# A change to a kernel

A Trainium2 kernel in raw Bass. Each change is traced through the code before it is run; then its result is given, and at the end why.

## The inputs

From the reference program:

~~~python
D_MODEL = 1024
BATCH = 1
SEQ = 256
DEPTH = 2
N_MIXERS = 2
N_LAYERS_A = (DEPTH + 1) // 2
N_LAYERS_B = DEPTH // 2
FOX_HEADS = 16
FOX_HEAD_DIM = D_MODEL // FOX_HEADS
Q_BLOCK = 128
FOX_IN = 4 * D_MODEL + FOX_HEADS
RET_HEADS = 4
RET_QK_DIM = D_MODEL // RET_HEADS
RET_V_DIM = 2 * D_MODEL // RET_HEADS
RET_CHUNK = 128
RET_IN = 2 * RET_HEADS * RET_QK_DIM + 2 * RET_HEADS * RET_V_DIM
N_GROUPS = 4
EXPERTS_PER_GROUP = 8
N_EXPERTS = N_GROUPS * EXPERTS_PER_GROUP
TOP_K = 2
EXPERT_FF = D_MODEL // 2
MOE_BLOCK = 128
EPS = 1e-6
NEG_INF = -1e30
ROPE_BASE = 10000.0
F32 = jnp.float32
CTX_LEN = 256
GRID_W = 64
MLSTM_HEADS = 4
MLSTM_HEAD_DIM = D_MODEL // 8
MLSTM_WIDTH = MLSTM_HEADS * MLSTM_HEAD_DIM
MLSTM_CHUNK = 128
FORGET_BIAS = 4.0
SGU_GROUPS = 4
SGU_WIDTH = D_MODEL // 4
SGU_CHUNK = 128
CONV_WIDTH = D_MODEL // 4
CONV_K = 31
MIX_WIDTH = MLSTM_WIDTH + SGU_WIDTH + CONV_WIDTH
FFN_HIDDEN = int(math.ceil(8 * D_MODEL / 3 / 256)) * 256
Q_OFF = 0
def setup_inputs(seed=0):
    out = dict(first_inputs(seed))
    for name, value in second_inputs(seed + 1).items():
        if name != "x":
            out[name + "_2"] = value
    return out
def setup_inputs(seed=0):
    import zlib
    import numpy as np
    out = dict(_drawn_inputs(seed))
    spreads = {}
    factors = {'ret_gn_gain': 4.829,
     'norm_mix': 3.15,
     'router_group_b': 5.827,
     'router_expert_b': 5.181,
     'norm1_g_2': 5.398,
     'mlstm_g_2': 39.253,
     'sgu_ln_g_2': 8.0,
     'sgu_ln_b_2': 8.0,
     'sgu_b_2': 8.0,
     'conv_b_2': 8.0,
     'conv_ln_g_2': 50.571,
     'conv_ln_b_2': 42.326,
     'norm2_g_2': 6.537,
     'final_g_2': 8.921}
    for name, (base, spread) in spreads.items():
        noise = np.random.default_rng([zlib.crc32(name.encode()), seed]).standard_normal(out[name].shape)
        drawn = base * np.exp(spread * noise) if base else spread * noise
        out[name] = __import__('jax').numpy.asarray(drawn.astype(out[name].dtype))
    for name, factor in factors.items():
        out[name] = (out[name] * factor).astype(out[name].dtype)
    return out
~~~

## The kernel

This version passes the check below. Parts that the changes do not touch are left out, as marked.

~~~python
import contextlib
from contextlib import ExitStack
import numpy as np
import concourse.bass as bass
from concourse import mybir
F32 = mybir.dt.float32
I32 = mybir.dt.int32
F32R = mybir.dt.float32r
ALU = mybir.AluOpType
ACT = mybir.ActivationFunctionType
AX = mybir.AxisListType
MUL, ADD, SUB, MAX, MIN = ALU.mult, ALU.add, ALU.subtract, ALU.max, ALU.min
P = 128
DM = 1024
KC = DM // P
T = 256
# ... lines 17 to 51 left out
    def up(self, key, by=1):
        self.n += by
        assert not self.final or self.value[key] == self.n, (key, self.n)
        assert self.final or key not in self.value, key
        self.value[key] = self.n
        return self.sem, by
    def at(self, key):
        return self.sem, (self.value[key] if self.final else 1)
class Turns:
    def __init__(self, items, kept):
        self.items, self.at, self.spot, self.past, self.gone = items, 0, {}, {}, {}
# ... lines 63 to 66 left out
        self.at, self.now = 0, [None] * len(self.items)
    def next(self, key):
        while self.at in self.held:
            self.at = (self.at + 1) % len(self.items)
        i = self.at
        self.at = (i + 1) % len(self.items)
# ... lines 73 to 77 left out
    def hold(self, key):
        self.held.add(self.spot[key])
    def release(self, key):
        self.held.discard(self.spot[key])
    def free(self, key, *events):
        self.gone.setdefault(key, [])
        self.gone[key] += [v for v in events if v not in self.gone[key]]
# ... lines 85 to 89 left out
    def then_inc(self, *_):
        return self
# ... lines 92 to 102 left out
def build(nc, A):
    ctx = ExitStack()
    with ctx:
# ... lines 106 to 139 left out
        eps, ones, ident = V("eps"), V("ones"), V("ident")
# ... lines 141 to 144 left out
        hi, lo, acc = sig("w_high"), sig("w_low"), sig("gemm_sum")
        ev_a, ev_v = sig("gemm_out_act"), sig("gemm_out_dve")
# ... lines 147 to 152 left out
        gm_v, gw_p = sig("mod_gain"), sig("norm_weight")
# ... lines 154 to 156 left out
        def events_wait(e, events):
            for s, k in events:
                e.wait_ge(*s.at(k))
# ... lines 160 to 202 left out
            def free(self, key, *events):
                self.gone[key] = list(events)
# ... lines 205 to 236 left out
            def hold(self, key):
                pass
            release = hold
            def free(self, key, *events):
                self.gone[key] = list(events)
# ... lines 242 to 272 left out
        class Gemm:
# ... lines 274 to 295 left out
            def out(self, j, o, u):
                return (self.name, j, o, u)
# ... lines 298 to 320 left out
            def act_high(self, act, upto):
                while self.made[0] < min(upto, len(self.items)):
                    it = self.items[self.made[0]]
                    self.made[0] += 1
                    self.pairs.next(it["key"])
                    src = self.source(it)
                    act.wait_ge(*self.ring.ready(it["load"]))
                    for s, k in self.opened if self.opened is not None and not it["at"] else self.pairs.freed(it["key"]):
                        act.wait_ge(*s.at(k))
                    act.activation(self.split_parts(it)[0].bitcast(F32R), src, ACT.Copy).then_inc(*hi.up(it["key"]))
                if self.after and upto > len(self.items):
                    self.after.act_high(act, upto - len(self.items))
# ... lines 333 to 339 left out
                    dve.tensor_tensor(low.bitcast(F32R), src, high, SUB).then_inc(*lo.up(it["key"]))
# ... lines 341 to 397 left out
            def evict(self, e, which, ev, it):
                jb = it["jb"]
                if not it["end"] or which not in jb["evac"]:
                    return
                for u in it["outs"]:
                    key = self.out(it["j"], it["o"], u)
                    ps = self.bk[key][0:min(P, it["n"]), 0:jb["outs"]] if jb["moving"] else self.bk[key][:, 0:it["n"]]
                    e.wait_ge(*acc.at((it["key"], u if self.bk is banks else it["outs"][-1])))
                    inst = jb["evac"][which](e, it["o"] // P + u if jb["moving"] else u, it["o"], it["n"], ps)
                    inst.then_inc(*ev.up(key))
                    self.bk.free(key, (ev, key))
# ... lines 409 to 432 left out
            def dve(self, dve):
                ahead = len(self.pairs.items)
# ... lines 435 to 438 left out
        def job(W, K, N, x, outs, xw, moving=True, bias=None, wide=512, back=False, **evac):
            return dict(back=back, W=W, K=K, N=N, x=x, outs=outs, xw=xw, moving=moving, bias=bias, wide=wide, evac=evac)
# ... lines 441 to 446 left out
        class Blocks:
            halved = True
            def __init__(self, W, first=0):
                self.W, self.first = W, first
            def part(self, g, kn, o, n):
                b, w = self.first + o // 256, min(n, 256)
                k = slice(g * w, (g + kn) * w)
                return self.W[b, :, k] if n <= 256 else self.W[b:b + 2, :, k]
# ... lines 455 to 459 left out
        class Norm:
# ... lines 461 to 474 left out
            def order(self):
# ... lines 476 to 504 left out
            def split_dve(self, dve, between=None, part=None):
                first, end = part or (0, len(self.pieces))
# ... lines 507 to 633 left out
        def out_proj_turns(pe, g, early, at=None, then=None):
# ... lines 635 to 646 left out
        def out_proj_act(act, g, early, at=None, then=None):
# ... lines 648 to 665 left out
            def at(self, i):
                n, m = len(self.units), self.steps
                return range(min(n, -(-n * i // m)), min(n, -(-n * (i + 1) // m)))
# ... lines 669 to 764 left out
        o_h, o_l = sig("o_high"), sig("o_low")
        def fox():
            room = Room("fox", 6, None, [])
            qt, wf, wfh, wfl = room("qt", KC, T), room("wf", KC, P), room("wfh", KC, P), room("wfl", KC, P)
            xh, xl = room("xh", KC, T), room("xl", KC, T)
            pairs = pair_buffers(room, 5)
            H, dh = 16, 64
            W = A["fox_w_in"][0]
            tmp, xt, rs = room("tmp", KC, T), room("xt", KC, T), room("rs", T)
            kt, gt, v = room("kt", KC, T), room("gt", KC, T), room("v", 2, DM)
# ... lines 775 to 789 left out
            X = lambda k: (xh[:, k, :], xl[:, k, :])
# ... lines 791 to 803 left out
            in_done = [(ev_a, proj.out(3, 512, 3))]
# ... lines 805 to 809 left out
            N = len(batches)
            room.after = [(av_v, N - 1)]
            outp = Gemm("fox_out", room, [
# ... lines 813 to 1073 left out
        def moe(L, before, opened, early_name, x_ready, beside, places, dense, cut):
# ... lines 1075 to 1077 left out
            xt, tmp, rs, xn = room("xt", KC, T), room("tmp", KC, T), room("rs", T), room("xn", 2, DM)
# ... lines 1079 to 1111 left out
                def up(b, k):
                    ring.load(sp, quarter("up", b, k), room, Wu[b, k], 2, DM)
# ... lines 1114 to 1260 left out
                dve.tensor_tensor(hs[0:64, :], hs[0:64, :], pq[K("up", b)][64:128, 0:256], MUL).then_inc(*up_v.up(K(b)))
# ... lines 1262 to 1361 left out
            def rest(e, fs):
                onehot, prepare, scatter, up, across, down, back = fs
# ... lines 1364 to 1667 left out
        def ret(before, opened, x_ready):
            room = Room("ret", 5, before, opened)
            qt, kt = room("qt", 4, 2, T), room("kt", 4, 2, T)
# ... lines 1671 to 1674 left out
            xh, xl = gth[:, 0:KC, :], gtl[:, 0:KC, :]
            pairs = pair_buffers(room, 4)
            W = A["ret_w_in"][0]
            tmp, rs = room("tmp", KC, T), room("rs", T)
# ... lines 1679 to 1687 left out
            X = lambda k: (xh[:, k, :], xl[:, k, :])
# ... lines 1689 to 1699 left out
            outp = Gemm("ret_out", room, [
# ... lines 1701 to 1704 left out
            in_done = [(ev_a, proj.out(3, 1536, 3)), (rot, ("k", 6))]
# ... lines 1706 to 1743 left out
            def pe(pe):
                norm.sums(pe)
                for it in proj.pe(pe):
                    u, late = divmod(it["at"] - first, 2)
# ... lines 1748 to 1758 left out
                def out(n):
                    for _ in range(n):
                        next(turns)
# ... lines 1762 to 1830 left out
            def dve(dve):
# ... lines 1832 to 1846 left out
                def centre(h):
                    dve.wait_ge(*ev_a.at(proj.out(2, 512 * h, 1)))
# ... lines 1849 to 1854 left out
                for it in proj.dve(dve):
# ... lines 1856 to 1858 left out
                    for j, m, name in ((0, qt, "q"), (1, kt, "k")):
                        if it["at"] == proj.last[j, 512] + 1:
                            dve.wait_ge(*ev_a.at(proj.out(j, 512, 3)))
# ... lines 1862 to 1878 left out
                def var(h):
# ... lines 1880 to 1884 left out
                    dve.tensor_tensor(gt[:, hs, :], gt[:, hs, :], bc(rs, [P, 4, T], 1), MUL).then_inc(*rn_v.up(h))
                    dve.wait_ge(*o_h.at(("ret", h)))
                    dve.tensor_tensor(gtl[:, hs, :].bitcast(F32R), gt[:, hs, :], gth[:, hs, :], SUB).then_inc(*o_l.up(("ret", h)))
# ... lines 1888 to 1890 left out
                events_wait(dve, in_done)
# ... lines 1892 to 1895 left out
        gr_p, gr_a, gate_v, gate_a = sig("gate_row_mm"), sig("gate_row"), sig("gate_step"), sig("gate_act")
        conv_v, ln_p, ln_v, ln_a = sig("conv_step"), sig("conv_sum"), sig("conv_centred"), sig("conv_act")
        sgu_v, sgu_a, sgu_p = sig("sgu_step"), sig("sgu_root"), sig("sgu_mm")
        vone, bks_a, kn_p, kn_a, gt_p, gt_a = sig("v_ones"), sig("bk_scaled"), sig("k_turned"), sig("k_copied"), sig("gate_turned"), sig("gate_cols")
# ... lines 1900 to 1902 left out
        lastm_v = sig("last_m")
        hs_a, hs_v, hr_a, hn_v, yt_p, yt_a = sig("h_sq_act"), sig("h_sum"), sig("h_root"), sig("h_scaled"), sig("h_turned"), sig("y_out")
        ff_h, ff_l = sig("ffn_high"), sig("ffn_low")
        def take(pe, bk, key, whole=False):
            bank = bk.whole(key) if whole and bk is not banks else bk.next(key)
            for s, k in bk.freed(key):
                pe.wait_ge(*s.at(k))
            return bank
        def residual(L, g0, v):
            mod = mods[:, 128 * L:128 * L + 96].rearrange("p (c v) -> p c v", v=2)
            def ev(e, j, o, n, ps):
                z = xr[:, j, v * T:(v + 1) * T]
                return e.scalar_tensor_tensor(z, ps, mod[:, g0 + j, v:v + 1], z, MUL, ADD)
            return ev
# ... lines 1917 to 1927 left out
        def mixer(L, v, get, part, room, bk, opened, npairs, wide, rate, deep, early_in=None, x_ready=None, xx=None, rs=None, lender=None):
            K = lambda *k: (L, v, *k)
            states_only = v == 0 and L == 1
            name = f"mix{L}{v}"
            xs, cn, last = xr[:, :, v * T:(v + 1) * T], states[L], last_m[:, L:L + 1]
# ... lines 1933 to 1941 left out
            xh, xl = xx[:, :, 0, :], xx[:, :, 1, :]
            yt, rs, tm = get("yt", KC, T), get("rs", T) if rs is None else rs, get("tm", KC, T)
# ... lines 1944 to 1946 left out
            dts = [tf[:, 512 * i:512 * i + 512].rearrange("p (h t) -> p h t", h=4) for i in range(2)]
            if not states_only:
                lngb, wst = get("lngb", 2, 256), get("wst", 4, P)
            if lender:
                get("edge", 80)
            if not states_only:
                qt, on = get("qt", 4, T), get("on", 2, 512)
            kt, vn = get("kt", 4, T), get("vn", 2, 4, 129)
            if not states_only:
                st6, mv, sr = get("st6", 2, 6), get("mv", 2, 2), get("sr", 2)
            graw, g_in, g_f, bks = tm[:, 6, :], get("g_in", T), get("g_f", T), get("bks", 4)
            rB, rU, rM = get("gB", T), get("gU", T), get("gM", T)
            nw = get("nw", 2, 2, P)
            mod, cs = None, get("cs", KC, 32) if v else None
            gg, g2 = (get("gain", KC) for _ in range(2)) if v and not L else (None, None)
            if states_only:
                pairs, part2 = npairs, get
            else:
                st1, part1 = part()
# ... lines 1966 to 1968 left out
                st2, part2 = part()
            kn = part2("kn", 2, 4, P)
            if v:
# ... lines 1972 to 1977 stand in the diff
                qss, sts = [part2("qs", 4, P) for _ in range(deep)], [part2("mst", 4, P)]
                if deep > 1:
                    sts += [tf[:, z:z + 512].rearrange("p (h t) -> p h t", h=4) for z in (1024, 1536)]
                rd = part2("rd", 4)
                st2.close()
                if v:
                    pairs2 = pairs
                    st1.close()
                else:
                    st3, part3 = part()
# ... lines 1988 to 1994 stand in the diff
            bcv, bu, bq, bk_ = V("bc", 4 * L, 4), V("bu", 2 * L, 2), V("bq", 4 * L, 4), V("bk", 4 * L, 4)
            if v and not L:
                norm = TwoNorms(name, xs, T, yt, on[:, 0, 0:T], rM, V("norm_final"), g2, x_ready)
                norm.split_to(tm, xh, xl, [(0, T, lambda c: gg[:, c:c + 1], gains(L, 0, 0, v)[0][3])])
            else:
                norm = Norm(early_in or name, xs, T, yt, rs, x_ready or (lambda c: []), early=bool(early_in), bk=bk)
# ... lines 2001 to 2015 left out
            jobs = dict(
# ... lines 2017 to 2021 left out
                sgu_v=lambda: job(Blocks(W, 9), KC, 256, XN, (0, 1), norm.done, moving=False, wide=256, bias=R("bs", 256 * L, 256),
# ... lines 2023 to 2030 left out
            at_ = {n: i for i, n in enumerate(where)}
            last_o = 512 - wide
            ends = {n: proj.last[i, last_o if n in "qkvo" else 0] for i, n in enumerate(where)}
            end = len(proj.items) - 1
            in_done = [(ev_a, proj.out(at_[where[-1]], last_o, 1)), (gate_v, K(18)), (lastm_v, K())]
# ... lines 2036 to 2042 stand in the diff
            early = Early(f"ffn{L}{v}", xs, T, [ut[:, 0, :], ut[:, 1, :]], x_done) if v else None
            conv_ops, conv_end = 0 if states_only else 43 if v else 65, K("taps") if v else (K("conv"), 65)
            ln_at = (ends["gate"] + 3 + -(-(20 + conv_ops) // rate)) // 2 * 2 + 1
# ... lines 2046 to 2051 stand in the diff
                return [] if states_only else [w for w in range(2) if ln_at + 2 * w > end]
            def loads(e):
                if lender:
                    proj.loads(e, 0, NLANE)
                    events_wait(e, lender.opened)
# ... lines 2057 to 2077 left out
            def pool(pool):
                events_wait(pool, opened)
                if v and not L:
                    norm.weights(pool)
                if mod:
                    mod.setup_pool(pool)
# ... lines 2084 to 2089 stand in the diff
                pool.dma_start(wst, A["sgu_wt"][L]).then_inc(*sgu_in.up(K(2), 16))
            def gate_rows_pe(pe):
                pe.wait_ge(*ev_a.at(proj.out(0, 0, 0)))
                for j in range(2):
                    bank, sel = take(pe, bk, K("row", j)), V("gsel", 16 * j, 16)[0:16]
                    pe.matmul(bank[0:8, 0:T], sel[:, 0:8], graw[0:16, :], start=True, stop=False)
                    pe.matmul(bank[0:8, 0:T], sel[:, 8:16], graw[0:16, ::-1], start=False, stop=True).then_inc(*gr_p.up(K(j)))
            def conv_sum_pe(pe, which):
                bank = take(pe, bk, K("ln", which))
                pe.wait_ge(*(ln_a.at(K("sq")) if which else conv_v.at(conv_end)))
                z = cva if which else cvg
                for c in range(2):
                    n = pe.matmul(bank[:, 0:T], ones, z[:, c, :], start=c == 0, stop=c == 1)
                n.then_inc(*ln_p.up(K(which)))
            def sgu_pe(pe, cs):
                for c in cs:
# ... lines 2106 to 2110 left out
                    pe.wait_ge(*sgu_v.at(K("shift")))
# ... lines 2112 to 2117 left out
            def decay_pe(pe, i, hp):
                d, a = order[i]
                s, time = turned(d, a)
                bank = take(pe, bk, K("decay", i, hp), whole=True)
                for j in range(2):
                    n = pe.matmul(bank[:, 256 * j:256 * j + 256], picked(0, 8, 4 * d + 2 * hp + j),
                                  nw[0:40, s, :, time].bitcast(F32R), start=True, stop=True)
                n.then_inc(*pl_p.up(K(i, hp)))
            def score_pe(pe, i):
                d, a = order[i]
                if i in outs:
                    bank = take(pe, bk, K("mscore", i), whole=True)
                    bv = bank[:, :].rearrange("p (h t) -> p h t", h=4)
                    for h in range(4):
                        n = pe.matmul(bv[:, h, :], kt[:, h, a * P:(a + 1) * P], qt[:, h, a * P:(a + 1) * P], start=True, stop=True)
                    n.then_inc(*ms_p.up(K(i)))
            def num_pe(pe, i, hp):
                d, a = order[i]
# ... lines 2136 to 2141 stand in the diff
                    h = 2 * hp + j
                    pe.matmul(pv[:, j, :], st[:, h, :], vn[:, a, h, :], start=True, stop=False)
                    n = pe.matmul(pv[:, j, :], qs[:, h, :], cn[:, d, h, :], start=False, stop=True)
# ... lines 2145 to 2161 left out
            def pe(pe):
# ... lines 2163 to 2171 left out
                for it in proj.pe(pe):
# ... lines 2173 to 2179 left out
                        gate_rows_pe(pe)
                    if not states_only:
                        if v and at == sgu_at + sgu_lag:
# ... lines 2183 to 2212 stand in the diff
                            yield
                        score_pe(pe, i)
                        yield
                    for hp in range(2):
                        if i - lag in outs:
                            num_pe(pe, i - lag, hp)
# ... lines 2219 to 2227 left out
                if v:
                    turns = out_proj_turns(pe, outp, early, None if L else 5, lambda: mod.turn_pe(pe, 1, 1))
                    next(turns)
                    next(turns)
# ... lines 2232 to 2237 stand in the diff
                    for h in range(4):
                        n = pe.transpose(bank[:, h * P:(h + 1) * P], hn[:, a, h * P:(h + 1) * P], ident)
                    n.then_inc(*yt_p.up(K(a)))
                    yield
                yield
                if v:
# ... lines 2244 to 2249 stand in the diff
                    act.activation((g_f if j else g_in)[0:8, :], bk[K("row", j)][0:8, 0:T], ACT.Copy).then_inc(*gr_a.up(K(j)))
                    bk.free(K("row", j), (gr_a, K(j)))
            def gate_logs_act(act):
                B = rB[0:8, :]
                act.wait_ge(*gate_v.at(K(1)))
                act.activation(B, B, ACT.Exp, scale=-1.0).then_inc(*gate_a.up(K("exp")))
                act.wait_ge(*gate_a.at(K("exp")))
                act.activation(B, B, ACT.Ln, bias=ones[0:8, 0:1]).then_inc(*gate_a.up(K("ln")))
            def conv_ln_act(act, which):
                if not which:
                    act.wait_ge(*ln_v.at(K("centred")))
                    act.activation(cva, cvg, ACT.Square).then_inc(*ln_a.up(K("sq")))
                    return
# ... lines 2263 to 2268 stand in the diff
                    act.activation(yt[:, 6 + c, :], cvg[:, c, :], ACT.Silu, bias=lb_[:, c:c + 1], scale=lg_[:, c:c + 1]).then_inc(
                        *ln_a.up(K("silu", c)))
            def decay_act(act, i, hp):
                if hp == 0:
                    wb_t.next(K(i))
                    for s, k in wb_t.freed(K(i)):
                        act.wait_ge(*s.at(k))
                bv = bk[K("decay", i, hp)][:, :].rearrange("p (h c t) -> p h c t", h=2, c=2)
                act.wait_ge(*pl_p.at(K(i, hp)))
                act.activation(wb_t[K(i)][:, 2 * hp:2 * hp + 2, :], bv[:, :, 1, :], ACT.Exp).then_inc(*pl_a.up(K(i, hp)))
            def weight_act(act, i, hp):
                d, a = order[i]
                dt = dts[i % 2]
                act.wait_ge(*pl_v.at(K(i, hp)))
                if i < 2:
                    act.wait_ge(*gt_a.at(K(1, "u")))
                for h in (2 * hp, 2 * hp + 1):
# ... lines 2286 to 2291 stand in the diff
                    lender.given_back(act)
                norm.squares(act, 0)
# ... lines 2294 to 2308 left out
                act.activation(nw.rearrange("p a c t -> p (a c) t").bitcast(F32R), bc(V("mask_z"), [P, 4, P], 1), ACT.Copy).then_inc(
# ... lines 2310 to 2315 left out
                act.activation(bks, bk_, ACT.Copy, scale=128 ** -0.5).then_inc(*bks_a.up(K()))
                yield
                for it in proj.act_paced(act):
# ... lines 2319 to 2327 left out
                        gate_logs_act(act)
                    if not states_only:
# ... lines 2330 to 2360 stand in the diff
                        decay_act(act, i, 1)
                        weight_act(act, i, 0)
                        yield
                        weight_act(act, i, 1)
                        yield
                    for _ in range(2 * (i - lag in outs) + 2 * (i >= lag and i - lag not in final)):
                        yield
# ... lines 2368 to 2373 stand in the diff
                act.activation(sq4[0], hn[:, 0, :].rearrange("p (h d) -> p h d", h=4), ACT.Square).then_inc(*hs_a.up(K(0)))
                yield
                ss = emt[:, 0:8]
                act.wait_ge(*hs_v.at(K(1, "sum")))
                act.activation(ss, ss, ACT.Sqrt, bias=eps, scale=1.0 / P).then_inc(*hr_a.up(K()))
                yield
                mg = V("mlstm_g", 4 * L, 4)
                for a in range(2):
                    act.wait_ge(*yt_p.at(K(a)))
                    for h in range(4):
                        act.activation(yt[:, h, a * P:(a + 1) * P], bk[K("yt", a)][:, h * P:(h + 1) * P], ACT.Copy, scale=mg[:, h:h + 1]).then_inc(
# ... lines 2385 to 2388 left out
                for k in range(4):
                    act.activation(xh[:, k, :].bitcast(F32R), yt[:, k, :], ACT.Copy).then_inc(*o_h.up((name, k)))
# ... lines 2391 to 2395 left out
            def gate_chain(dve):
                def step(inst):
                    n[0] += 1
                    inst.then_inc(*gate_v.up(K(n[0])))
                def ready():
                    dve.wait_ge(*gate_v.at(K(n[0])))
# ... lines 2402 to 2409 left out
                dve.wait_ge(*gate_a.at(K("ln")))
                step(dve.scalar_tensor_tensor(fi, fi, 0.0, B, MIN, SUB))
                yield
                if v:
                    dve.wait_ge(*lastm_v.at((L, 0)))
# ... lines 2415 to 2439 left out
                dve.tensor_copy(last[0:8, :], prev).then_inc(*lastm_v.up(K()))
                yield
            def turned(d, a):
                s = 1 - a if d else a
                return s, slice(None, None, -1) if d else slice(None)
            def conv(dve):
# ... lines 2446 to 2449 left out
                dve.wait_ge(*ev_a.at(proj.out(at_["conv_g"], 0, 1)))
# ... lines 2451 to 2496 left out
            def conv_ln_dve(dve, which):
                ct, ps = cvg, bk[K("ln", which)][:, 0:T]
                if not which:
                    dve.wait_ge(*ln_p.at(K(0)))
                    for c in range(2):
                        n = dve.scalar_tensor_tensor(ct[:, c, :], ps, -1.0 / 256, ct[:, c, :], MUL, ADD)
                    n.then_inc(*ln_v.up(K("centred")))
                    bk.free(K("ln", 0), (ln_v, K("centred")))
                    return
                dve.wait_ge(*ln_a.at(K("root")))
                dve.reciprocal(rs, rs).then_inc(*ln_v.up(K("rstd")))
                dve.wait_ge(*ln_v.at(K("rstd")))
                dve.tensor_tensor(ct, ct, bc(rs, [P, 2, T], 1), MUL).then_inc(*ln_v.up(K("scaled")))
# ... lines 2510 to 2536 left out
            def decay_dve(dve, i, hp):
                d, a = order[i]
                bv = bk[K("decay", i, hp)][:, :].rearrange("p (h c t) -> p h c t", h=2, c=2)
                dve.wait_ge(*pl_a.at(K(i, hp)))
                dve.tensor_tensor(dts[i % 2][:, 2 * hp:2 * hp + 2, :], bv[:, :, 0, :], bc(masks[d], [P, 2, P], 1), ADD).then_inc(*pl_v.up(K(i, hp)))
                bk.free(K("decay", i, hp), (pl_v, K(i, hp)))
            def prelude_dve(dve, i):
                d, a = order[i]
                le = P - 1 if d == 0 else 0
                s0, s1 = a * P, (a + 1) * P
                dt, wb = dts[i % 2], wb_t[K(i)]
                if i in outs:
                    qs, st = qs_t.next(K(i)), st_t.next(K(i))
                    for s, k in qs_t.freed(K(i)):
                        dve.wait_ge(*s.at(k))
                    dve.wait_ge(*pl_a.at(K(i, 1)))
                    dve.tensor_tensor(qs, qt[:, :, s0:s1], wb, MUL).then_inc(*qs_v.up(K(i)))
                    wb_t.free(K(i), (qs_v, K(i)))
                    if v and i not in final:
                        dve.tensor_copy(wle[:, i, :], wb[:, :, le]).then_inc(*qs_v.up(K(i, "last")))
                        wb_t.free(K(i), (qs_v, K(i, "last")))
                    dve.wait_ge(*ms_p.at(K(i)))
                    dve.wait_ge(*pd_a.at(K(i, 1)))
                    dve.tensor_tensor(st, bk[K("mscore", i)][:, :].rearrange("p (h t) -> p h t", h=4), dt, MUL).then_inc(*ms_v.up(K(i)))
                    bk.free(K("mscore", i), (ms_v, K(i)))
                if i not in final:
                    ks = ks_t.next(K(i))
                    for s, k in ks_t.freed(K(i)):
                        dve.wait_ge(*s.at(k))
                    dve.wait_ge(*pd_a.at(K(i, 1)))
                    if i < 2:
                        dve.wait_ge(*kn_a.at(K(1)))
                    dve.tensor_tensor(ks, kn[:, a], bc(dt[:, :, le], [P, 4, P], 2), MUL).then_inc(*ks_v.up(K(i)))
            def num_dve(dve, i, hp):
                d, a = order[i]
                pv = bk[K("num", i, hp)][:, 0:258].rearrange("p (h n) -> p h n", h=2)
                em = emt[:, 8 * d + 4 * a + 2 * hp:8 * d + 4 * a + 2 * hp + 2]
                seq = in_order(dve, v_step, K("den", i, hp))
                dve.wait_ge(*mo_p.at(K(i, hp)))
                if i < 2:
                    dve.wait_ge(*gt_a.at(K(1, "m")))
# ... lines 2578 to 2590 left out
            def state_dve(dve, i, hp):
# ... lines 2592 to 2596 left out
                dve.wait_ge(*(qs_v.at(K(i, "last")) if v else pl_a.at(K(i, hp))))
# ... lines 2598 to 2607 left out
            def dve(dve):
                events_wait(dve, opened)
# ... lines 2610 to 2633 left out
                for it in proj.dve_paced(dve):
# ... lines 2635 to 2646 left out
                    if not states_only:
                        if 0 <= at - sgu_at < 2:
                            sgu_dve(dve, at - sgu_at)
                        if v and at == sgu_at + sgu_lag:
# ... lines 2651 to 2667 stand in the diff
                    yield
# ... lines 2669 to 2675 stand in the diff
                        for hp in range(2):
                            decay_dve(dve, i, hp)
                            yield
                        prelude_dve(dve, i)
# ... lines 2680 to 2684 left out
                    for hp in range(2):
                        if i >= lag and i - lag not in final:
                            state_dve(dve, i - lag, hp)
                            yield
# ... lines 2689 to 2694 stand in the diff
                        dve.tensor_tensor(sq4[a], h4, h4, MUL).then_inc(*hs_v.up(K(a, "sq")))
                        dve.wait_ge(*hs_v.at(K(a, "sq")))
                    else:
                        dve.wait_ge(*hs_a.at(K(a)))
                    dve.tensor_reduce(ss[:, 4 * a:4 * a + 4], sq4[a], AX.X, ADD).then_inc(*hs_v.up(K(1 - a, "sum")))
# ... lines 2700 to 2713 left out
                for k in range(4):
                    dve.wait_ge(*o_h.at((name, k)))
                    dve.tensor_tensor(xl[:, k, :].bitcast(F32R), yt[:, k, :], xh[:, k, :], SUB).then_inc(*o_l.up((name, k)))
# ... lines 2717 to 2724 left out
        def ffn(L, v, room, lane, bk, opened, pairs, wide, x_ready, early_in=None, rs=None):
# ... lines 2726 to 2730 left out
            rs = room("rs", T) if rs is None else rs
            sg = Turns([room("sg", T) for _ in range(2)], kept)
            mod = Modulation(name, room, [(1, 2)], row=sg.items[0]) if v and not L else None
            st, get = room.part()
            sq, tm = get("sq", KC, T), get("tm", KC, T)
            st.close()
            st, get = room.part()
            hx = get("hx", 22, 2, T)
            st.close()
            xh, xl = xx[:, :, 0, :], xx[:, :, 1, :]
# ... lines 2741 to 2743 left out
            X = lambda k: (xh[:, k, :], xl[:, k, :])
# ... lines 2745 to 2750 left out
            def up_out(e, c, ps):
                s = sg[K(c)]
                e.wait_ge(*ev_a.at(up.out(2 * (c // 2), 0, c % 2)))
# ... lines 2754 to 2772 left out
            def loads(e):
                if not v:
                    up.loads(e, 0, NLANE)
                    events_wait(e, room.opened)
# ... lines 2777 to 2887 left out
        def context_ffn(room, lane, bk, rs):
            st, get = room.part()
# ... lines 2890 to 2895 left out
            st, get = room.part()
# ... lines 2897 to 2962 left out
        for L in range(2):
# ... lines 2964 to 3001 left out
    for which in range(2):
# ... lines 3003 to 3106 left out
~~~

## The check

Each version is built for the chip and then run in the instruction-level simulator with its race detector on. The run must end, and the outputs must be finite and agree with the reference within bounds. A version can fail by a data race, a semaphore race, a deadlock, NaN or inf, wrong values, a read of memory that it has not written, or a refusal by the build. The simulator fills memory that was never written with NaN and refuses most reads of bytes that still belong to an earlier tile. The race detector takes semaphore waits and drains, with what follows from them, as order. Queue order serves between TensorE's matmuls and transposes, except in the row-tile case below; on another engine it does not order a compute instruction's write after an earlier compute instruction's read, whatever the distance. It also counts as data races, when nothing orders them, two engines on one PSUM bank and 32-partition quadrant, reads included; two matmuls from different row tiles of one tiling mode into one bank and quadrant; and two Pool instructions in which different Q7 cores both read or both write the same 16 partitions, the cores being counted from each operand's start partition. A wait on an engine's compute instruction covers its earlier compute instructions. Most reads of SBUF or PSUM bytes last written under another tensor's name are refused, padding included.

## Change 1, to the kernel above

~~~diff
--- before.py
+++ after.py
@@ -1972,6 +1972,8 @@
                 mod = Modulation(name, room, [(1, 2 if L else 1)], 4 if L else 0, row=kn[:, 0].rearrange("p h d -> p (h d)"), cs=cs)
             wbs, kss = ([part2(n, 4, P) for _ in range(min(deep, 2))] for n in ("wb", "ks"))
             wle = part2("wle", 2, 4) if v else None
+            if v:
+                dts = [part2("dt", 4, P), dts[0]]
             qs_t, st_t, ks_t, wb_t = None, None, Turns(kss, kept), Turns(wbs, kept)
             if not states_only:
                 hn = part2("hn", 2, 512)
@@ -1988,7 +1990,8 @@
                     pairs2 = pair_buffers(part3, npairs)
                     st3.close()
                 qs_t, st_t = Turns(qss, kept), Turns(sts, kept)
-            emt, ut_ = rs[:, 0:16], rs[:, 32:48]
+            em = get("em", 48) if v else rs
+            emt, ut_ = em[:, 0:16], em[:, 32:48]
             W = A["w_in_blocks"][L]
             X = lambda k: (xh[:, k, :], xl[:, k, :])
             XN = lambda k, a: (xh[:, k, a * P:(a + 1) * P], xl[:, k, a * P:(a + 1) * P])
@@ -2036,7 +2039,7 @@
             if not states_only:
                 in_done += [(ln_a, K("silu", 1)), (sgu_v, K("gated", 1))]
                 outp = Gemm(f"{name}_out", room, [
-                    job(Blocks(A["w_out_blocks"][L]), KC, DM, X, T, lambda k: [(o_l, (name, k))], wide=wide, back=bool(v), v=residual(L, 16, v))], pairs2,
+                    job(Blocks(A["w_out_blocks"][L]), KC, DM, X, T, lambda k: [low_of(k)], wide=wide, back=bool(v), v=residual(L, 16, v))], pairs2,
                     opened=None if v else [(yt_a, K(1, 3))], bk=bk)
             per = wide // P
             x_done = lambda c: [(ev_v, outp.out(0, wide * (c // per), c % per))]
@@ -2046,6 +2049,11 @@
             sgu_at, sgu_lag = None if states_only else ends["sgu_v"] + 1, 9 if v else 3
             order = [(0, 0), (1, 1), (0, 1), (1, 0)]
             lag = deep - 1
+            ahead = 2 if v else 0
+            gates_done = [(gate_v, K(18)), (lastm_v, K())]
+            scores_in = None if states_only else (ev_a, proj.out(at_["k"], last_o, wide // P - 1))
+            o_out_done = None if states_only else (ev_a, proj.out(at_["o"], 0, 1))
+            low_of = lambda k: (gw_p, (name, "low", k)) if v and k >= 4 else (o_l, (name, k))
             outs = [] if states_only else [0, 1, 2, 3]
             final = [2, 3] if v else []
             def late():
@@ -2084,6 +2092,10 @@
                 pool.memset(vn[:, :, :, 128:129], 1.0).then_inc(*vone.up(K()))
                 if not states_only:
                     gate_tables(pool)
+                if v:
+                    for k in range(4, KC):
+                        pool.wait_ge(*o_h.at((name, k)))
+                        pool.tensor_tensor(xl[:, k, :].bitcast(F32R), yt[:, k, :], xh[:, k, :], SUB).then_inc(*gw_p.up((name, "low", k)))
             def gate_tables(pool):
                 pool.dma_start(lngb[:, 0, :], A["sgu_ln_g_2"][L:L + 1, :].to_broadcast([P, 256])).then_inc(*sgu_in.up(K(0), 16))
                 pool.dma_start(lngb[:, 1, :], A["sgu_ln_b_2"][L:L + 1, :].to_broadcast([P, 256])).then_inc(*sgu_in.up(K(1), 16))
@@ -2136,6 +2148,8 @@
                 st, qs = st_t[K(i)], qs_t[K(i)]
                 bank = take(pe, bk, K("num", i, hp), whole=True)
                 pv = bank[:, 0:258].rearrange("p (h n) -> p h n", h=2)
+                if v and i == 0 and hp == 0:
+                    pe.wait_ge(*ev_a.at(proj.out(at_["v"], last_o, 1)))
                 pe.wait_ge(*ms_v.at(K(i)))
                 pe.wait_ge(*cn_v.at(state_before(i)))
                 for j in range(2):
@@ -2183,30 +2197,34 @@
                             sgu_pe(pe, range(2))
                         elif not v and at - sgu_at - sgu_lag in (0, 2):
                             sgu_pe(pe, [(at - sgu_at - sgu_lag) // 2])
-                        if at in (ln_at, ln_at + 2):
+                        if at in (ln_at, ln_at + (3 if v else 2)):
                             conv_sum_pe(pe, (at - ln_at) // 2)
-                    yield
-                for which in late():
-                    conv_sum_pe(pe, which)
-                    yield
-                events_wait(pe, in_done)
-                for a in range(2):
-                    bank = take(pe, bk, K("kn", a), whole=True)
-                    for h in range(4):
-                        n = pe.transpose(bank[:, h * P:(h + 1) * P], kt[:, h, a * P:(a + 1) * P], ident)
-                    n.then_inc(*kn_p.up(K(a)))
-                    yield
-                for d in range(2):
-                    bank = take(pe, bk, K("gcol", d))
-                    if d:
-                        pe.wait_ge(*gate_a.at(K("turned")))
-                    for i, r_ in enumerate((g_in, g_f) if d else (rM, rU)):
+                    if v and at == end - 3:
+                        pe.wait_ge(*scores_in[0].at(scores_in[1]))
                         for a in range(2):
-                            n = pe.matmul(bank[:, 8 * i + 4 * a:8 * i + 4 * a + 4], r_[0:8, a * P:(a + 1) * P],
-                                          ident[0:8, 4 * d:4 * d + 4], start=True, stop=True)
-                    n.then_inc(*gt_p.up(K(d)))
-                yield
-                for i in range(len(order) + lag):
+                            keys_pe(pe, a)
+                    if v and at == end - 2:
+                        events_wait(pe, gates_done)
+                        gate_columns_pe(pe)
+                    if v and at == end:
+                        for a in range(2):
+                            bk.hold(proj.out(at_["o"], 0, a))
+                    if v and at >= end - 1:
+                        for hp in range(2):
+                            decay_pe(pe, at - end + 1, hp)
+                        score_pe(pe, at - end + 1)
+                    yield
+                if not v:
+                    for which in late():
+                        conv_sum_pe(pe, which)
+                        yield
+                    events_wait(pe, in_done)
+                    for a in range(2):
+                        keys_pe(pe, a)
+                        yield
+                    gate_columns_pe(pe)
+                    yield
+                for i in range(ahead, len(order) + lag):
                     if i < len(order):
                         for hp in range(2):
                             decay_pe(pe, i, hp)
@@ -2232,6 +2250,9 @@
                 if mod:
                     for unit in mod.units[4:8]:
                         mod.unit_pe(pe, unit)
+                if v:
+                    for a in range(2):
+                        bk.release(proj.out(at_["o"], 0, a))
                 for a in range(2):
                     bank = take(pe, bk, K("yt", a), whole=True)
                     pe.wait_ge(*hn_v.at(K(a)))
@@ -2244,6 +2265,21 @@
                     run(turns)
                 else:
                     yield from outp.pe(pe)
+            def keys_pe(pe, a):
+                bank = take(pe, bk, K("kn", a), whole=True)
+                for h in range(4):
+                    n = pe.transpose(bank[:, h * P:(h + 1) * P], kt[:, h, a * P:(a + 1) * P], ident)
+                n.then_inc(*kn_p.up(K(a)))
+            def gate_columns_pe(pe):
+                for d in range(2):
+                    bank = take(pe, bk, K("gcol", d))
+                    if d:
+                        pe.wait_ge(*gate_a.at(K("turned")))
+                    for i, r_ in enumerate((g_in, g_f) if d else (rM, rU)):
+                        for a in range(2):
+                            n = pe.matmul(bank[:, 8 * i + 4 * a:8 * i + 4 * a + 4], r_[0:8, a * P:(a + 1) * P],
+                                          ident[0:8, 4 * d:4 * d + 4], start=True, stop=True)
+                    n.then_inc(*gt_p.up(K(d)))
             def gate_rows_act(act):
                 for j in range(2):
                     act.wait_ge(*gr_p.at(K(j)))
@@ -2263,6 +2299,9 @@
                 act.wait_ge(*ln_p.at(K(1)))
                 act.activation(rs, bk[K("ln", 1)][:, 0:T], ACT.Sqrt, bias=eps, scale=1.0 / 256).then_inc(*ln_a.up(K("root")))
                 bk.free(K("ln", 1), (ln_a, K("root")))
+                if not v:
+                    conv_silu_act(act)
+            def conv_silu_act(act):
                 lg_, lb_ = V("cln_g", 2 * L, 2), V("cln_b", 2 * L, 2)
                 act.wait_ge(*ln_v.at(K("scaled")))
                 for c in range(2):
@@ -2286,6 +2325,20 @@
                     c = 8 * d + 4 * a + h
                     n = act.activation(dt[:, h, :], dt[:, h, :], ACT.Exp, bias=ut_[:, c:c + 1])
                 n.then_inc(*pd_a.up(K(i, hp)))
+            def turned_gates_act(act):
+                act.activation(g_in[0:8, :], rM[0:8, ::-1], ACT.Copy)
+                act.activation(g_f[0:8, :], rU[0:8, ::-1], ACT.Copy).then_inc(*gate_a.up(K("turned")))
+            def keys_act(act, a):
+                act.wait_ge(*kn_p.at(K(a)))
+                act.activation(kn[:, a], bk[K("kn", a)][:, :].rearrange("p (h d) -> p h d", h=4), ACT.Copy).then_inc(*kn_a.up(K(a)))
+                bk.free(K("kn", a), (kn_a, K(a)))
+            def gate_columns_act(act):
+                for d in range(2):
+                    bank = bk[K("gcol", d)]
+                    act.wait_ge(*gt_p.at(K(d)))
+                    act.activation(emt[:, 8 * d:8 * d + 8], bank[:, 0:8], ACT.Exp, scale=-1.0).then_inc(*gt_a.up(K(d, "m")))
+                    act.activation(ut_[:, 8 * d:8 * d + 8], bank[:, 8:16], ACT.Copy).then_inc(*gt_a.up(K(d, "u")))
+                    bk.free(K("gcol", d), (gt_a, K(d, "u")))
             def act(act):
                 events_wait(act, opened)
                 if lender:
@@ -2330,31 +2383,38 @@
                         if at == sgu_at:
                             act.wait_ge(*sgu_v.at(K("stats")))
                             act.activation(sr, mv[:, :, 1], ACT.Sqrt, bias=eps).then_inc(*sgu_a.up(K()))
-                        if at in (ln_at, ln_at + 2):
+                        if at in (ln_at, ln_at + (3 if v else 2)):
                             conv_ln_act(act, (at - ln_at) // 2)
-                    yield
-                for which in late():
-                    conv_ln_act(act, which)
-                    yield
-                events_wait(act, in_done)
-                act.activation(g_in[0:8, :], rM[0:8, ::-1], ACT.Copy)
-                act.activation(g_f[0:8, :], rU[0:8, ::-1], ACT.Copy).then_inc(*gate_a.up(K("turned")))
-                for a in range(2):
-                    act.wait_ge(*kn_p.at(K(a)))
-                    act.activation(kn[:, a], bk[K("kn", a)][:, :].rearrange("p (h d) -> p h d", h=4), ACT.Copy).then_inc(*kn_a.up(K(a)))
-                    bk.free(K("kn", a), (kn_a, K(a)))
-                    if not states_only:
-                        for k in (4 + 2 * a, 5 + 2 * a):
-                            act.activation(xh[:, k, :].bitcast(F32R), yt[:, k, :], ACT.Copy).then_inc(*o_h.up((name, k)))
-                    yield
-                for d in range(2):
-                    bank = bk[K("gcol", d)]
-                    act.wait_ge(*gt_p.at(K(d)))
-                    act.activation(emt[:, 8 * d:8 * d + 8], bank[:, 0:8], ACT.Exp, scale=-1.0).then_inc(*gt_a.up(K(d, "m")))
-                    act.activation(ut_[:, 8 * d:8 * d + 8], bank[:, 8:16], ACT.Copy).then_inc(*gt_a.up(K(d, "u")))
-                    bk.free(K("gcol", d), (gt_a, K(d, "u")))
-                yield
-                for i in range(len(order) + lag):
+                    if v and at == end - 3:
+                        events_wait(act, gates_done)
+                        turned_gates_act(act)
+                        for a in range(2):
+                            keys_act(act, a)
+                    if v and at == end - 1:
+                        gate_columns_act(act)
+                        break
+                    yield
+                if v:
+                    for i in range(ahead):
+                        decay_act(act, i, 0)
+                        decay_act(act, i, 1)
+                        weight_act(act, i, 0)
+                        weight_act(act, i, 1)
+                else:
+                    for which in late():
+                        conv_ln_act(act, which)
+                        yield
+                    events_wait(act, in_done)
+                    turned_gates_act(act)
+                    for a in range(2):
+                        keys_act(act, a)
+                        if not states_only:
+                            for k in (4 + 2 * a, 5 + 2 * a):
+                                act.activation(xh[:, k, :].bitcast(F32R), yt[:, k, :], ACT.Copy).then_inc(*o_h.up((name, k)))
+                        yield
+                    gate_columns_act(act)
+                    yield
+                for i in range(ahead, len(order) + lag):
                     if i < len(order):
                         decay_act(act, i, 0)
                         yield
@@ -2368,6 +2428,17 @@
                 if states_only:
                     return
                 if v:
+                    last = proj.items[-1]
+                    act.wait_ge(*acc.at((last["key"], 1)))
+                    act.wait_ge(*sgu_v.at(K("gated", 1)))
+                    for k in (4, 5):
+                        act.activation(xh[:, k, :].bitcast(F32R), yt[:, k, :], ACT.Copy).then_inc(*o_h.up((name, k)))
+                    outp.act_high(act, 2)
+                    conv_silu_act(act)
+                    act.wait_ge(*ln_a.at(K("silu", 1)))
+                    for k in (6, 7):
+                        act.activation(xh[:, k, :].bitcast(F32R), yt[:, k, :], ACT.Copy).then_inc(*o_h.up((name, k)))
+                    proj.evict(act, "a", ev_a, last)
                     outp.act_high(act, 4)
                     set_table(act, ACT.Sqrt)
                 act.wait_ge(*mo_v.at(K(3, 1)))
@@ -2651,17 +2722,24 @@
                             sgu_dve(dve, 2, range(2))
                         elif not v and at - sgu_at - sgu_lag in (0, 2):
                             sgu_dve(dve, 2, [(at - sgu_at - sgu_lag) // 2])
-                        if at in (ln_at, ln_at + 2):
+                        if at in (ln_at, ln_at + (3 if v else 2)):
                             conv_ln_dve(dve, (at - ln_at) // 2)
+                    if v and at >= end - 1:
+                        if at == end - 1:
+                            events_wait(dve, [scores_in, (sgu_v, K("gated", 1))])
+                        for hp in range(2):
+                            decay_dve(dve, at - end + 1, hp)
+                        prelude_dve(dve, at - end + 1)
                     yield
                 run(chains or taps)
                 run(settle)
-                for which in late():
-                    conv_ln_dve(dve, which)
-                    yield
-                events_wait(dve, in_done)
+                if not v:
+                    for which in late():
+                        conv_ln_dve(dve, which)
+                        yield
+                    events_wait(dve, in_done)
                 for a in range(2):
-                    if not states_only:
+                    if not states_only and not v:
                         for k in (4 + 2 * a, 5 + 2 * a):
                             dve.wait_ge(*o_h.at((name, k)))
                             dve.tensor_tensor(xl[:, k, :].bitcast(F32R), yt[:, k, :], xh[:, k, :], SUB).then_inc(*o_l.up((name, k)))
@@ -2669,7 +2747,7 @@
                 if v == 0:
                     dve.memset(cn, 0.0).then_inc(*cn_v.up(K("zero")))
                 yield
-                for i in range(len(order) + lag):
+                for i in range(ahead, len(order) + lag):
                     if v and i == len(order):
                         outp.dve_low(dve, 2)
                     if i < len(order):
@@ -2689,6 +2767,8 @@
                 if states_only:
                     return
                 ss = emt[:, 0:8]
+                if v:
+                    dve.wait_ge(*o_out_done[0].at(o_out_done[1]))
                 for a in (1, 0):
                     h4 = hn[:, a, :].rearrange("p (h d) -> p h d", h=4)
                     if a:
~~~

### Trace

1. The diff, hunk by hunk.
   - For `v`, `dts` becomes `[part2("dt", 4, P), dts[0]]`. Old `dts[1]`, `tf[:, 512:1024]`, is no longer used.
   - `em = get("em", 48) if v else rs`, with `emt` and `ut_` cut from it, after the part stacks close.
   - `outp` waits through `low_of(k)`.
   - New names: `ahead`, `gates_done`, `scores_in`, `o_out_done`, `low_of`.
   - Pool writes `xl[:, 4..7]` and increments `gw_p`.
   - `num_pe` waits for the v eviction.
   - PE runs keys at `end - 3`, gate columns at `end - 2`, and decay and score for i = 0, 1 at `end - 1` and `end`. It holds the two o banks and releases them before `yt`.
   - ACT mirrors this and breaks at `end - 1`. Silu, the copies into `xh` 4..7 and the last eviction come after its loop.
   - DVE runs decay and prelude for 0, 1 inside the projection, then waits `o_out_done` before the squares.

2. `dts`: does i = 1 overwrite live bytes? `dts[1]` is `tf[:, 0:512]`, written by `decay_dve` at `at == end`. DVE first passes `events_wait(dve, [scores_in, (sgu_v, K("gated", 1))])`. `sts[1]` is `tf[:, 1024:1536]`, written in prelude 1. `tf[:, 512:1024]` stays free for later readers. The views that conv and SGU hold in this area are left out. The visible waits order SGU, and `conv_ln_dve(1)` comes earlier.

3. `low_of`: for k = 5, PE waits `gw_p` at `(name, "low", 5)`. Pool waits `o_h` at k, then writes. `o_h` for 4 and 5 follows ACT's waits on `acc` for the last item and on `sgu_v` `gated`. So PE has finished reading the old `xh` and `xl`, and `yt` is ready. For 6 and 7, ACT waits for its own silu 1. `gw_p` increments here come from Pool in its program order. The operands are SBUF, legal for Pool. Closed.

4. Banks: can score 0 land on an o bank before the hold? The item count per job is left out. If o has two items, the bank sequence is v0 v1, kn kn, gcol gcol, o o, then decay 0 twice on the old v banks and score 0 on kn0. Decay 1 and score 1 take the next three. The hold at `end` precedes those, and i = 2 then skips o. With more o items the sequence would differ, but no printed line shows that.

5. Cycle at the head start: DVE prelude 0 needs `pl_a`, `pd_a`, `ms_p` and `kn_a`. PE issues score 0 at `end - 1` without needing DVE's prelude. ACT reaches decay 0 straight after the break. ACT decay 1 needs PE at `end`, and that item's low part depends at most on DVE having finished prelude 0. Gate events at `end - 2` depend on chain steps paced by `rate`, which is left out. `ln_at` is computed from 20 + 43 such steps. No cycle appears.

6. Late o eviction: `proj.evict(act, "a", ev_a, last)` follows silu on ACT. DVE's wait on `o_out_done` therefore covers silu too. PE releases the o banks and `take` waits on their freed events. Closed.

7. `em`: which bytes does it get? The order is `st2.close()`, then for `v` `pairs2 = pairs` and `st1.close()`, then `em = get("em", 48)`. Every other `get` call printed in the mixer precedes `st1, part1 = part()`. In `ffn`, `st.close()` followed by a fresh `room.part()` (`sq`, `tm`, then `hx`) is how one space is used for two sets of tensors, so a close gives the space back. In the non-`v` branch, `st3, part3 = part()` likewise places new pairs in space given back by `st2`. A `get` after `st1.close()` would thus start where part 1 started, over 192 bytes of a tensor still in use. The allocator's lines are left out.

8. What would share those bytes? Part 1 in `v` stays open around part 2 and closes beside `pairs2 = pairs`. This suggests that it holds the pair buffers, though the lines are left out. Suppose `em` overlaps one pair. ACT writes `emt` and `ut_` at `end - 1`, having waited for `gt_p`, so PE work through item `end - 2` is covered. If the pair serves `end`, PE's read of it is unordered with that write.

9. Suppose the pair served an earlier item. The rotation then returns to it in the output projection. `outp.act_high(act, 2)` and `outp.act_high(act, 4)` run on ACT before `act.wait_ge(*mo_v.at(K(3, 1)))`. DVE still reads `em` in `num_dve(3, 1)` and later writes `ss = emt[:, 0:8]`. The pair's freed events name PE use of the pair and not the reads of `em`. Nothing orders the writes of `outp.act_high(act, 4)` with that read either. In the old code `emt` lay in `rs`, allocated before the parts, so this could not arise.

10. Weighing: pool lows, bank holds, the late eviction and the cross-engine head start each close by a quoted wait, as far as lines are printed. The one place left is the `get` after the closes. If space is given back on close, a race on those 192 bytes comes first, whichever pair it is. A name-mismatch read would be the next form. If the hidden allocator keeps the parts' extent for `get`, the version passes. The forecast leans narrowly to the race.

Verdict before the run: it fails with a data race (chance of passing: 50 in 100).

### Result

The version failed with a data race.

~~~text
RaceCondition: Single-core race (core 0)
WRITE(high_261) without proper synchronization with prior op READ(em_282) which is DVE instruction #1375, but this WRITE is only synchronized with DVE instructions through #1372.
Prior Instruction I-27038 : DVE TensorScalarPtr wait:S[gate_cols]>=11 out=[dt.float32@rd_281_set:[[4, 128], [1, 2]]] in=[dt.float32@bank0_set+128:[[512, 128], [129, 2]], -1, dt.float32@em_282_set+12:[[48, 128], [1, 2]]] op0=AluOpType.mult reverse0=False op1=AluOpType.max reverse1=False apply_transpose=False is_tensor_scalar_addr=False is_scalar_tensor_tensor=True is_tensor_tensor_scan=False negate_second_output=False  update:S[dve_step]++1
Current Instruction I-22853 : ACT Activation wait:S[gemm_sum]>=652 out=[dt.float32r@high_261_set:[[1024, 128], [1, 1024]]] in=[dt.float32@ring1__14_set:[[2048, 128], [256, 2], [1024, 2], [1, 256]], 0, 1, 0] func=ActivationFunctionType.Copy  update:S[w_high]++1
~~~

## Trying a fix

Step 9 found it: DVE #1375 reads `em_282` at +12, hence `num_dve(1, 0)`; ACT's split into `high_261` is ordered only through #1372. The `get("em", 48)` after the closes caused it. `em` needs bytes outside the pairs; part 2, which holds `rd`, provides them.

~~~diff
--- before.py
+++ after.py
@@ -1973,4 +1973,5 @@
             wbs, kss = ([part2(n, 4, P) for _ in range(min(deep, 2))] for n in ("wb", "ks"))
             wle = part2("wle", 2, 4) if v else None
+            em = part2("em", 48) if v else rs
             if v:
                 dts = [part2("dt", 4, P), dts[0]]
@@ -1991,5 +1992,4 @@
                     st3.close()
                 qs_t, st_t = Turns(qss, kept), Turns(sts, kept)
-            em = get("em", 48) if v else rs
             emt, ut_ = em[:, 0:16], em[:, 32:48]
             W = A["w_in_blocks"][L]
~~~

Allocated while part 2 is open, `em` lies beside `hn` and `rd`, which are in use over the same late steps, and likely apart from the pairs. The peak grows by 192 bytes per partition, so a full room could refuse the build. A later race in the deferred silu or the output projection may also have been hidden. Both risks look smaller than the chance of a clean run. Chance of passing: 71 in 100.

The patched version passed the check.

The run confirms that `em` in part 2 is free of the race and fits. It was not run on a chip. The patch cures the overlap rather than quieting the check: no wait is added, and no part of the change is given up. The forecast's peak growth of 192 bytes is a guess at `Room`'s left-out lines; the pass shows only that the space suffices. No other printed `get` follows `st1.close()`.

## Why change 1 failed

A tensor may take a closed part's bytes only if every read or write, on those bytes, of what is kept from that part is ordered before the tensor's first write or after its last use. `pairs2 = pairs` keeps the pairs in use for `outp`, and a pair's freed events do not name readers of `em`. Before the change `emt` was cut from `rs`, allocated before the parts. On a chip the engines run unsynchronised, per the Trainium skill's overview, so the ACT write can replace the floor values before DVE reads them; likely harm, not run.

The trace in hindsight. The forecast of a data race was right, though held narrowly. Step 7 decided it, from the order of `st1.close()` and `get("em", 48)`. Step 9 named the right pair of accesses in kind; the reported read is `num_dve(1, 0)` and not the named `num_dve(3, 1)`. Steps 7 and 8 rested on a guess about `Room` and about what part 1 holds; the failing run settles that `em` overlapped a pair's high buffer. Step 8's race with PE inside the projection is not what was reported. Step 4 assumed two o items, and steps 2 and 5 leaned on left-out lines; the patched version keeps those parts of the change and passes.

To carry over. When a change adds an allocation from an outer room, check whether it stands after a nested part was closed, and whether a name kept from that part, such as `pairs2 = pairs`, is still read or written with nothing to order those accesses before the new tensor's first write or after its last use.
